# A change to a kernel

A Trainium2 kernel in raw Bass. Each change is traced through the code before it is run; then its result is given, and at the end why.

## The inputs

From the reference program:

~~~python
D_MODEL = 1024
BATCH = 1
SEQ = 512
DEPTH = 2
N_MEM = 256
GROUP_WIDTH = 512
D_MIX = 4 * GROUP_WIDTH
NORM_EPS = 1e-6
RET_HEADS = 4
RET_HEAD_DIM = 128
RET_CHUNK = 128
ROPE_BASE = 10000.0
SSD_HEADS = 8
SSD_HEAD_DIM = 64
SSD_GROUPS = 2
SSD_STATE = 128
SSD_CONV = 4
SSD_CHUNK = 128
SSD_BC = SSD_GROUPS * SSD_STATE
SSD_CONV_DIM = GROUP_WIDTH + 2 * SSD_BC
SSD_NORM_GROUP = GROUP_WIDTH // SSD_GROUPS
DT_MIN = 1e-3
DT_MAX = 1e-1
A_INIT_MIN = 1.0
A_INIT_MAX = 16.0
SB_HEADS = 4
SB_HEAD_DIM = 128
SB_BLOCK = 128
MEM_HEADS = 4
MEM_HEAD_DIM = 128
IN_SIZES = (GROUP_WIDTH, GROUP_WIDTH, GROUP_WIDTH, GROUP_WIDTH,
            SSD_CONV_DIM, GROUP_WIDTH, SSD_HEADS,
            GROUP_WIDTH, GROUP_WIDTH, GROUP_WIDTH, GROUP_WIDTH,
            GROUP_WIDTH, GROUP_WIDTH)
D_IN = sum(IN_SIZES)
D_FF = 2816
D_POOL = 256
POOL_WINDOWS = (2, 4, 8, 16)
POOL_GROUP = D_POOL // len(POOL_WINDOWS)
D_CONV = 256
CONV_WIDTH = 3
NA_HEADS = 8
NA_HEAD_DIM = 64
GRID_W = 64
def setup_inputs(seed=0):
    out = dict(first_inputs(seed))
    for name, value in second_inputs(seed + 1).items():
        if name != "x":
            out[name + "_2"] = value
    return out
def setup_inputs(seed=0):
    import zlib
    import numpy as np
    out = dict(_drawn_inputs(seed))
    spreads = {}
    factors = {'d_skip': 4.763,
     'ssd_norm_g': 3.315,
     'mem_norm_g': 8.0,
     'pool_scale_2': 2.943,
     'rpb_2': 8.0}
    for name, (base, spread) in spreads.items():
        noise = np.random.default_rng([zlib.crc32(name.encode()), seed]).standard_normal(out[name].shape)
        drawn = base * np.exp(spread * noise) if base else spread * noise
        out[name] = jnp.asarray(drawn.astype(out[name].dtype))
    for name, factor in factors.items():
        out[name] = (out[name] * factor).astype(out[name].dtype)
    return out
~~~

## The kernel

This version passes the check below. Parts that the changes do not touch are left out, as marked.

~~~python
from contextlib import ExitStack
from itertools import chain
import numpy as np
import concourse.bass as bass
from concourse import mybir
F32 = mybir.dt.float32
F32R = mybir.dt.float32r
ALU = mybir.AluOpType
ACT = mybir.ActivationFunctionType
AX = mybir.AxisListType
P = 128
DEPTH = 2
SEQ = 512
D = 1024
TILES = SEQ // P
DCH = D // P
N_MEM = 256
GW = 512
HEADS = 4
HD = 128
SSD_H = 8
D_FF = 2816
EPS = 1e-6
LN_EPS = 1e-5
ALPHA = (2.0 * DEPTH) ** 0.25
SCALE = HD ** -0.5
NEG = -1e30
LN_EXP = "natural_log_exp_and_others"
KB = 4
BC = 512
BLOCK1 = 38
BLOCK2 = 82
UNITS1 = 23
READ1 = (0, 1, 2, 3, 4, 5, 12, 13, 6, 7, 10, 11, 8, 9, 14, 15, 16, 17, 20, 21, 18, 19, 22, 23, 24, 25, 26, 27,
         30, 31, 28, 32, 33, 29, 34, 35, 36, 37)
C_H_STEPS = range(1, 33)
UNITS2 = 2 * (11 + 4) + 5 + 2
FF_HALVES = ((6, (4, 4, 4)), (5, (4, 4, 2)))
NA_H = 8
NA_D = 64
GRID_W = 64
NA_R = 8
CONV2 = 256
LOG_G = np.log(1.0 - 2.0 ** (-5.0 - np.arange(HEADS, dtype=np.float32))).astype(np.float32)
RET_DECAY = [float(x) for x in np.exp(np.float32(P) * LOG_G)]
PER_LAYER = dict(
    b_bm=1, b_g=8, b_gc=8, b_raw=1, conv_silu=8, d_bc=4, d_e=4, d_in=4, d_kv=4, d_sc=4, d_skip=4,
    d_st=3, d_t=4, d_y=4, d_yu=4, dt_ab=1, dt_al=1, dt_cs=1, dt_da=1, dt_ex=3, dt_ln=1, dt_p=1,
    dt_row=1, dt_sub=1, dt_t=1, m_log=4, m_nb=4, m_o=4, m_p=16, m_pt=4, m_ptc=4, m_y=4, n_m=32, n_o=32, n_oh=4, n_ol=4, n_p=32,
    n_pn=32, n_s=32, n_t=32, n_tc=32, p_t=2, p_tc=2, p_y=2, perm_hi=1, perm_lo=1, r_kv=3, r_s=4, r_sm=4,
    r_st=12, r_y=4, r_yu=4, ret_ready=1, rot_cos=8, rot_done=8, rot_used=8, rz_t=3, rz_used=3, s_cum=4,
    s_ln=4, s_log=4, s_pv=4, s_pvu=4, s_sp=4, s_w=4, wdt_h=1, wdt_l=1, x_added=4, x_t=4, x_tc=8, y2h=4,
# ... lines 53 to 58 stand in the diff
    inv = f(10000.0) ** (-np.arange(0, HD, 2, dtype=f) / f(HD))
    ang = np.arange(SEQ, dtype=f)[:, None] * inv[None, :].astype(f)
    cos, sin = np.cos(ang).T, np.sin(ang).T
    rot = np.zeros((P, P), f)
    rot[i[64:], i[:64]] = -1.0
    rot[i[:64], i[64:]] = 1.0
    rel = (i[None, :] - i[:, None]).astype(f)
    intra = np.stack([np.where(rel >= 0, np.exp(np.maximum(rel, 0) * g), 0) * f(SCALE) for g in LOG_G], 1)
    xi = np.stack([np.broadcast_to(np.exp((i + 1).astype(f) * g), (P, P)) for g in LOG_G], 1)
    zeta = np.stack([np.exp((P - 1 - i).astype(f) * g) * f(SCALE) for g in LOG_G], 1)
    first = {
        "cos": np.concatenate([cos, cos]), "sin": np.concatenate([sin, sin]), "rot": rot,
        "upto": (i[:, None] <= i[None, :]), "minus_from": -1.0 * (i[:, None] >= i[None, :]), "minus_ones": -np.ones((P, P)),
        "upto_neg": np.where(i[:, None] <= i[None, :], 0, NEG), "before": (i[:, None] < i[None, :]),
        "before_neg": np.where(i[:, None] < i[None, :], 0, NEG),
        "intra": intra.reshape(P, -1), "xi": xi.reshape(P, -1), "zeta": zeta,
    }
    cl = i // NA_R
    def mask(qb, kb):
        c, k = 16 * qb + cl[:, None], 16 * kb + cl[None, :]
        lo = np.clip(c - 8, 0, GRID_W - 16)
        return np.where((k >= lo) & (k < lo + 16), 0, NEG)
    masks = np.stack([mask(0, 0), mask(2, 1), mask(1, 1), mask(1, 2), mask(3, 3)], 1)
    assert (mask(0, 1) == mask(1, 2)).all() and (mask(3, 2) == mask(2, 1)).all() and (mask(2, 2) == mask(1, 1)).all()
    sel = np.zeros((P, NA_R, P))
    for k in range(NA_R):
        sel[k - i % NA_R + 7, k, i] = 1.0
    pool = np.zeros((P, 4, 4, 144))
    t = np.arange(SEQ)
    for g, w in enumerate((2, 4, 8, 16)):
        lo, hi = np.clip(t - w // 2, 0, SEQ), np.clip(t - w // 2 + w, 0, SEQ)
        m = ((t[:, None] >= lo[None]) & (t[:, None] < hi[None])) / (hi - lo)[None].astype(f) - np.eye(SEQ)
        for c in range(4):
            for col in range(144):
                tt = 128 * c + col - 8
                if 0 <= tt < SEQ:
                    pool[:, g, c, col] = m[128 * c:128 * c + 128, tt]
    second = {"masks": masks.reshape(P, -1), "pool": pool.reshape(P, -1)}
    return {"ident": np.eye(P)}, first, second, {"sel": sel.reshape(P, -1)[:15]}
def columns(parts):
    at, out = 0, {}
    for name, a in parts.items():
        out[name] = (at, at + a.shape[1])
        at += a.shape[1]
    return out, at
def build(nc, x_in, mem_in, stream, const0, const1, const2, rows1, conv1, w_dt, ln_rows, pool_w, cols2, rpb, sel_in, out):
    c0, c1, c2, _ = constants()
    _, N0 = columns(c0)
    at1, N1 = columns(c1)
    at2, N2 = columns(c2)
    ctx = ExitStack()
    with ctx:
        def sb(name, shape, dt=F32, on=ctx):
            return on.enter_context(nc.sbuf_tensor(name, shape, dt))
# ... lines 113 to 124 stand in the diff
        rs_r = sb("rs_r", [P, 16])
# ... lines 126 to 132 stand in the diff
        wdt = sb("wdt", [P, 8, 8], on=one)
        wdt_hi = sb("wdt_hi", [P, 8, 8], F32R, on=one)
        wdt_lo = sb("wdt_lo", [P, 8, 8], F32R, on=one)
        fA = sb("fA", [P, 4, 512], on=one)
        fB = sb("fB", [P, 4, 512], on=one)
        tA = sb("tA", [P, 4, 512], on=one)
        tB = sb("tB", [P, 4, 512], on=one)
        mix = sb("mix", [P, 4, 512], on=one)
        y_acc = sb("y_acc", [P, TILES, D], on=one)
        xn = sb("xn", [P, 2, 1024], on=one)
        state = sb("state", [P, 512], on=one)
# ... lines 144 to 163 stand in the diff
            y2_hi = sb("y2_hi", [P, 8, SEQ], F32R, on=over)
            y2_lo = sb("y2_lo", [P, 8, SEQ], F32R, on=over)
        with ExitStack() as over:
            sb("below_y2_lo", [P, 3 * 4 * SEQ + NA_H * 5 * P + 8 * SEQ], on=over)
            ln_rows_t = sb("ln_rows_t", [P, 1024], on=over)
# ... lines 169 to 174 stand in the diff
        conv_out = lnr[:, 0, :]
        shifted = shift_t[:, :].rearrange("p (h k e) -> p h k e", h=8, k=8)
        raw_rows = work[:, 0:1984]
        rpb_rows = poolw[:, :, :].rearrange("p a b -> p (a b)")
        gate_b = work[:, 1920:2944]
        def p_slot(i):
            return work[:, (i % 3) * 384:(i % 3) * 384 + 384]
        def pt_slot(i):
            return work[:, (3 + i % 2) * 384:(3 + i % 2) * 384 + 384]
        def c1v(name):
            a, b = at1[name]
            return cst[:, a:b]
        def c2v(name):
            a, b = at2[name]
            return cst2[:, a:b]
        I = ident[:, 0:P]
        G = ctx.enter_context(nc.psum_tensor("G", [P, 4, 512], F32))
        A = ctx.enter_context(nc.psum_tensor("A", [P, 4, 512], F32))
        raw_in = [sem("raw_in0"), sem("raw_in1")]
        hi_done = sem("hi_done")
        lo_done = sem("lo_done")
        blk_used = sem("blk_used")
        g_done = [sem(f"g_done{i}") for i in range(3)]
        g_free = [sem(f"g_free{i}") for i in range(4)]
        const_in, x_loaded, out_done = sem("const_in"), sem("x_loaded"), sem("out_done")
        const1_in = sem("const1_in")
        const2_in = sem("const2_in")
        stage = {}
        def st(name):
            if name not in stage:
                stage[name] = sem(name)
            return stage[name]
        landed = {n: sem(n) for n in "row_in pre_g_in mem_g_in conv_in wdt_in mem_in ln_in poolw_in col2_in rpb_in sel_in shift_in lnt_in".split()}
        def param(eng, l, name, k=1, per=1):
            eng.wait_ge(landed[name], l * (16 * per) + 16 * k)
        for n in ("perm_hi perm_lo row_used ln_bias ln_z ln_t ln_c tp v_done v_hi v_lo x_res y_scaled x_added rs_in rs_out act_chain dve_chain "
                  "tr_src tr_done tr_hi tr_lo "
                  "ff_hi ff_lo "
                  "m_log m_nb m_p m_pt m_ptc m_o m_y "
                  "rot_done rot_used rot_cos ret_ready rz_t rz_used r_s r_sm r_y r_kv r_yu r_st "
                  "s_log s_ln s_sp s_cum s_w s_pv s_pvu "
                  "conv_silu x_t x_tc dt_p dt_ab dt_ln dt_da dt_cs dt_sub dt_ex dt_al wdt_h wdt_l "
                  "dt_row dt_t d_skip d_in d_kv d_bc d_t d_e d_sc d_y d_yu d_st "
                  "b_g b_gc b_bm b_raw p_t p_tc p_y z_y y2h y2l n_s n_m n_p n_pn n_t n_tc n_o n_oh n_ol").split():
            st(n)
        S = stage
        def so_far(l, name):
            return l * PER_LAYER[name]
        def bcast(ap, shape):
            return ap.to_broadcast(shape)
        block = ctx.enter_context(nc.Block())
        def perm_view(ap):
            return ap.rearrange("p (r c) -> p c r", c=GRID_W)
        @block.sync
        def _(sp):
            order = [l * BLOCK1 + i for l in range(DEPTH) for i in READ1]
            order += range(DEPTH * BLOCK1, DEPTH * (BLOCK1 + BLOCK2))
            for i, b in enumerate(order):
                s = i % 2
                sp.wait_ge(lo_done, i + 1)
                sp.dma_start(raw[:, s, :, :].rearrange("p k n -> p (k n)"), stream[b:b + 1].rearrange("o p n -> (o p) n")).then_inc(raw_in[s], 16)
            for t in range(TILES):
                sp.wait_ge(S["x_res"], 4 * (3 * DEPTH - 1) + t + 1)
                sp.dma_start(out[0, t * P:t * P + P, :], x[:, t, :]).then_inc(out_done, 16)
            sp.wait_ge(out_done, 16 * TILES)
        @block.tensor
        def _(pe):
            mm = nc.tensor.matmul
            pe.sem_inc(blk_used, 2)
            class Pos:
                pair, off, ubase, u = 0, 0, 0, 0
            def gemm_steps(kbs, jobs, operand_ready=None, fine=False):
                c = 0
                for b, nk in enumerate(kbs):
                    s = Pos.off % 2
                    pe.wait_ge(lo_done, 2 * Pos.pair + Pos.off + 3)
                    if operand_ready:
                        operand_ready(c + nk)
                    for n, (bank, emits) in enumerate(jobs):
                        if b == 0:
# ... lines 255 to 277 left out
            def feat(bank, hi, lo, col, n=SEQ, at=0, own_start=True):
# ... lines 279 to 286 left out
            def tok(bank, hi, lo, tile, col=0, n=BC, at=0, own_start=True):
                o = G[:, bank, at:at + n]
                def emit(c, wh, wl, start, stop):
                    a, b = hi[:, c, tile * P:tile * P + P], lo[:, c, tile * P:tile * P + P]
                    k = dict(skip_group_check=True) if n < BC else {}
# ... lines 292 to 295 left out
            def feat4(n=SEQ):
# ... lines 297 to 303 left out
            def out_steps():
                return gemm_steps((4,), [(o, [tok(o, mixT_hi, mixT_lo, o)]) for o in range(4)])
            def features_and_turns(start, late=None):
                steps = feature_steps()
                advance(steps, start)
                for t in range(TILES):
# ... lines 310 to 336 left out
            def gemm_token_halves(L, jobs):
# ... lines 338 to 342 left out
                for p in range(2):
                    for b in range(2):
# ... lines 345 to 348 left out
                        for n, (bank, emits) in enumerate(jobs[p]):
# ... lines 350 to 352 left out
                            for e, emit in enumerate(emits):
                                for k in range(KB):
                                    last = emit(4 * b + k, w_hi[:, s, k, :], w_lo[:, s, k, :], b == 0 and k == 0,
                                                b == 1 and k == KB - 1)
# ... lines 357 to 365 left out
            def gemm_last_half(kbs, order, hi, lo, between):
# ... lines 367 to 371 left out
                emits = [tok(t, hi, lo, t) for t in range(TILES)]
# ... lines 373 to 402 left out
            def mem_attention():
                results_read()
                fill = chain(feature_steps(), token_steps())
                for q in range(TILES):
# ... lines 407 to 414 left out
                    pm = sA[:, 0:1024]
# ... lines 416 to 421 left out
                    for h in range(HEADS):
                        for k in range(2):
                            last = mm(A[:, 0, h * P:h * P + P], sB[:, (2 * h + k) * P:(2 * h + k + 1) * P],
# ... lines 425 to 427 left out
            def retention():
# ... lines 429 to 446 left out
                for c in range(TILES):
# ... lines 448 to 452 left out
                    if c < 3:
                        if c:
                            pe.wait_ge(S["r_st"], so_far(l, "r_st") + 4 * c)
                        for h in range(HEADS):
                            last = mm(A[:, 2, h * P:h * P + P], sB[:, c * 512 + h * P:c * 512 + h * P + P],
# ... lines 458 to 463 left out
                    for h in range(HEADS):
                        last = mm(A[:, 1, h * P:h * P + P], xn[:, 0, h * P:h * P + P], tA[:, c, h * P:h * P + P],
                                  start=True, stop=(c == 0))
                        if c:
                            last = mm(A[:, 1, h * P:h * P + P], sA[:, h * 512 + c * P:h * 512 + c * P + P],
# ... lines 469 to 472 left out
            def stick():
# ... lines 474 to 476 left out
                for h in range(HEADS):
                    if h:
                        pe.wait_ge(S["s_w"], so_far(l, "s_w") + h)
                    for i in range(4):
                        n = (4 - i) * P
                        last = mm(flat[:, SB_AT[i]:SB_AT[i] + n], fB[:, h, i * P:i * P + P], fA[:, h, i * P:SEQ],
# ... lines 483 to 487 left out
                    for i in range(4):
                        for k in range(i, 4):
                            w, n = (k - i) * P, (4 - k) * P
                            mm(flat[:, SB_AT[i] + w:SB_AT[i] + w + n], c1v("minus_from" if k == i else "minus_ones"),
                               sB[:, SB_AT[k]:SB_AT[k] + n], start=False, stop=False, skip_group_check=True)
# ... lines 493 to 503 left out
                    for j in range(4):
                        for i in range(j + 1):
                            last = mm(A[:, 3, j * P:j * P + P], sA[:, SB_AT[i] + (j - i) * P:SB_AT[i] + (j - i + 1) * P],
# ... lines 507 to 509 left out
            def ssd():
# ... lines 511 to 521 left out
                for t in range(TILES):
# ... lines 523 to 534 left out
                for c in range(TILES):
# ... lines 536 to 549 left out
                for c in range(TILES):
# ... lines 551 to 566 left out
                    if c < 3:
                        for g in range(2):
                            last = mm(A[:, 1, g * 256:g * 256 + 256], xn[:, c // 2, (c % 2) * 256 + g * P:(c % 2) * 256 + g * P + P],
                                      sA[:, c * 512 + g * 256:c * 512 + g * 256 + 256], start=True, stop=True)
# ... lines 571 to 574 left out
                    for h in range(SSD_H):
                        last = mm(A[:, 3, h * 64:h * 64 + 64], sB[:, 1024 + h * P:1024 + h * P + P],
# ... lines 577 to 579 left out
            def last_out():
                first = out_steps()
                base = N.tr
                for t in range(TILES):
# ... lines 584 to 587 left out
                pe.wait_ge(S["tr_lo"], base + TILES)
                advance(first, 1)
                finished(first)
                tok4(kbs=(4,), hi=mixT_hi, lo=mixT_lo)
# ... lines 592 to 660 left out
            def pool_mixer():
# ... lines 662 to 664 left out
                for ch in range(2):
                    for gg in range(2):
                        g = 2 * ch + gg
                        for c in range(4):
                            lo, hi = max(0, 128 * c - 8), min(SEQ, 128 * c + 136)
                            o = c2v("pool")[:, (4 * g + c) * 144 + lo - (128 * c - 8):(4 * g + c) * 144 + hi - (128 * c - 8)]
                            last = mm(A[64 * gg:64 * gg + 64, ch, lo:hi], work[:, c * 256 + g * 64:c * 256 + g * 64 + 64], o,
                                      start=(c == 0), stop=(c == 3), skip_group_check=True)
                    last.then_inc(S["p_t"], 1)
                for ch in range(2):
                    pe.wait_ge(S["p_tc"], so_far(l, "p_tc") + ch + 1)
                    mm(A[:, 2 + ch, :], poolw[:, ch, :], y2tmp(ch), start=True, stop=True).then_inc(S["p_y"], 1)
            def y2tmp(ch):
                return conv_out[:, ch * 512:ch * 512 + 512]
            def neighbourhood():
# ... lines 680 to 682 left out
                combos = [(h, j) for h in range(NA_H) for j in range(4)]
# ... lines 684 to 752 left out
        def _(act):
# ... lines 754 to 765 left out
            def split(nk=KB):
# ... lines 767 to 769 left out
                fn(w_hi[:, s, 0:nk, :], raw[:, s, 0:nk, :], ACT.Copy).then_inc(hi_done, 1)
# ... lines 771 to 809 left out
            def normed(L, t):
                rsqrt(1, t, preload=False)
                act.wait_ge(S["ln_bias"], 4 * L + t + 1)
                fn(x[:, t, :], x[:, t, :], ACT.Identity, scale=rs_r[:, t:t + 1],
                   bias=nmx[:, 0, t:t + 1]).then_inc(S["ln_z"], 1)
            def normed_operand(L, pair):
                for bank in range(4):
                    act.wait_ge(S["tp"], 8 * L + 4 * pair + bank + 1)
                    v = xT_f[:, 2 * bank:2 * bank + 2, 256 * pair:256 * pair + 256]
                    for i in range(2):
                        c = 2 * bank + i
                        last = fn(v[:, i, :], A[:, bank, 256 * i:256 * i + 256], ACT.Identity,
                                  scale=lnc[:, L, 0, c:c + 1], bias=lnc[:, L, 1, c:c + 1])
# ... lines 823 to 838 left out
            def mem_attention():
                for q in range(TILES):
# ... lines 841 to 852 left out
                    for h in range(HEADS):
                        fn(sA[:, h * 256:h * 256 + 256], A[:, h // 2, (h % 2) * 256:(h % 2) * 256 + 256], ACT.Exp,
# ... lines 855 to 857 left out
                tr_hi(mixT_hi, TILES, 1)
            def stick():
                act.preload_act_table_set(LN_EXP)
                flat = A[:, :, :].rearrange("p b n -> p (b n)")[:, 0:1280]
                for h in range(HEADS):
# ... lines 863 to 865 left out
                    link(fn(sB[:, 0:1280], flat, ACT.Abs))
                    link(fn(sB[:, 0:1280], sB[:, 0:1280], ACT.Exp, scale=-1.0))
                    fn(sB[:, 0:1280], sB[:, 0:1280], ACT.Ln, bias=1.0).then_inc(S["s_ln"], 1)
# ... lines 869 to 871 left out
                    fn(sA[:, 0:1280], flat, ACT.Exp).then_inc(S["s_w"], 1)
# ... lines 873 to 878 left out
                tr_hi(mixT_hi, TILES, 1)
# ... lines 880 to 885 left out
            def ssd():
# ... lines 887 to 903 left out
                for c in range(TILES):
# ... lines 905 to 911 left out
                    fn(sB[:, 0:1024], sB[:, 0:1024], ACT.Exp).then_inc(S["d_e"], 1)
# ... lines 913 to 916 left out
            for l in range(DEPTH):
# ... lines 918 to 939 left out
                tr_hi(mixT_hi, TILES, 1)
# ... lines 941 to 951 left out
                tr_hi(mixT_hi, TILES, 1)
# ... lines 953 to 956 left out
            def ffn(L, bias_rows=None):
                for n, (units, downs) in enumerate(FF_HALVES):
                    for u in range(units):
                        split()
                        for i in range(2):
                            done(i)
                            act.wait_ge(g_free[2 + i], Pos.ubase + Pos.u + 1)
                            fn(work[:, i * 512:i * 512 + 512], G[:, i, :], ACT.Silu).then_inc(g_free[i], 1)
                        for i in range(2):
                            act.wait_ge(g_free[2 + i], Pos.ubase + Pos.u + 2)
                            fn(h_hi[:, 2 * u + i, :], work[:, 1024 + i * 512:1536 + i * 512],
# ... lines 968 to 970 left out
                        if L == 0 and n == 0 and u == 1:
                            act.wait_ge(S["ln_t"], 1)
                            fn(lnc[:, :, :, :].rearrange("p a b c -> p (a b c)"), A[:, 0, 0:48 * DEPTH],
# ... lines 974 to 993 left out
            for l in range(DEPTH):
# ... lines 995 to 1007 left out
                def ub():
                    for b in range(2):
                        done(b)
                        param(act, Pos.l, "shift_in", 16, 16)
                        fn(work[:, b * 512:b * 512 + 512], G[:, b, :], ACT.Copy).then_inc(g_free[b], 1)
# ... lines 1013 to 1030 left out
                for ch in range(2):
                    act.wait_ge(S["p_y"], so_far(l, "p_y") + ch + 1)
                    fn(y2_hi[:, 4 + ch, :], A[:, 2 + ch, :], ACT.Copy, scale=col2[:, ch, 3:4]).then_inc(S["y2h"], 1)
                combos = [(h, j) for h in range(NA_H) for j in range(4)]
                def exps(i):
# ... lines 1036 to 1039 left out
                    fn(w, w, ACT.Exp, bias=nmx[:, 0, i:i + 1], accum_out=nmx[:, 1, i:i + 1]).then_inc(S["n_p"], 1)
# ... lines 1041 to 1060 left out
                for b in range(2):
                    done(b)
                    fn(work[:, b * 512:b * 512 + 512], G[:, b, :], ACT.Copy).then_inc(g_free[b], 1)
# ... lines 1064 to 1074 left out
        def _(dve):
# ... lines 1076 to 1085 left out
            def split(nk=KB):
                s = Pos.off % 2
                dve.wait_ge(hi_done, 2 * Pos.pair + Pos.off + 1)
                tt(w_lo[:, s, 0:nk, :], raw[:, s, 0:nk, :], w_hi[:, s, 0:nk, :].bitcast(F32),
# ... lines 1090 to 1129 left out
            def rms_operand(src, tiles, g, meanwhile, loaded):
# ... lines 1131 to 1134 left out
                rsqrt(tiles, 1.0 / D, EPS)
                loaded()
                for t in range(tiles):
                    stt(out=x_tile(t), in0=src(t), scalar=rs_r[:, t:t + 1], in1=row[:, g:g + D],
# ... lines 1139 to 1145 left out
            def mem_attention():
                for q in range(TILES):
# ... lines 1148 to 1156 left out
                    nc.vector.tensor_copy(sB[:, 0:1024], A[:, 2:4, :].rearrange("p b n -> p (b n)")).then_inc(S["m_ptc"], 1)
# ... lines 1158 to 1163 left out
                dve.wait_ge(S["m_y"], so_far(l, "m_y") + TILES)
# ... lines 1165 to 1169 left out
            def low(t):
                dve.wait_ge(S["tr_hi"], N.tr + 1)
                tt(mixT_lo[:, :, t * P:t * P + P], A[:, N.tr % 4, :].rearrange("p (c t) -> p c t", c=4),
                   mixT_hi[:, :, t * P:t * P + P].bitcast(F32), ALU.subtract).then_inc(S["tr_lo"], 1)
                N.tr += 1
            def mixed(prepare=None):
                for t in range(TILES):
# ... lines 1177 to 1180 left out
                for t in range(TILES):
# ... lines 1182 to 1191 left out
            def last_out(finish):
                for t in range(TILES):
# ... lines 1194 to 1196 left out
                low(TILES - 1)
# ... lines 1198 to 1208 left out
            def retention():
# ... lines 1210 to 1220 left out
                for c in range(3):
                    dve.wait_ge(S["rz_t"], so_far(l, "rz_t") + c + 1)
                    ins = tt(sB[:, c * 512:c * 512 + 512].rearrange("p (h n) -> p h n", h=4),
# ... lines 1224 to 1228 left out
                for h in range(HEADS):
                    link(tt(sA[:, h * 512:h * 512 + 512].rearrange("p (c n) -> p c n", c=4),
                            fA[:, h, :].rearrange("p (c n) -> p c n", c=4),
                            xi[:, h:h + 1, :].to_broadcast([P, 4, P]), ALU.mult))
                for c in range(TILES):
# ... lines 1234 to 1266 left out
            def stick():
                flat = A[:, :, :].rearrange("p b n -> p (b n)")[:, 0:1280]
                E = sB[:, 0:1280]
                for h in range(HEADS):
# ... lines 1271 to 1274 left out
                    for i in range(4):
                        e = sB[:, SB_AT[i]:SB_AT[i] + P]
# ... lines 1277 to 1305 left out
            def ssd():
# ... lines 1307 to 1332 left out
                for c in range(TILES):
# ... lines 1334 to 1338 left out
                def weighted(c):
                    f2 = fA[:, c, :].rearrange("p (h n) -> p h n", n=64)
                    link(tt(f2, tA[:, c, :].rearrange("p (h n) -> p h n", n=64), per_head(dl[:, 8 * c:8 * c + 8]), ALU.mult))
                    if c < 3:
                        link(tt(sA[:, c * 512:c * 512 + 512].rearrange("p (h n) -> p h n", n=64), f2,
                                per_head(small[:, 8, 8 * c:8 * c + 8]), ALU.mult))
                def gated_squares(c):
                    m = mix[:, c, :]
                    link(tt(m, m, tB[:, c, :], ALU.mult))
                    for g in range(2):
                        v = m[:, g * 256:g * 256 + 256]
                        link(nc.vector.tensor_tensor_reduce(out=sB[:, 512 + g * 256:768 + g * 256], in0=v, in1=v, scale=1.0,
# ... lines 1351 to 1354 left out
                for c in range(TILES):
# ... lines 1356 to 1359 left out
                    t = sB[:, 0:1024].rearrange("p (h n) -> p h n", n=P)
# ... lines 1361 to 1367 left out
                    for g in range(2):
                        ins = tt(sB[:, 1024 + g * 512:1536 + g * 512].rearrange("p (h n) -> p h n", n=P),
                                 sB[:, g * 512:g * 512 + 512].rearrange("p (h n) -> p h n", n=P),
                                 A[:, 2, g * P:g * P + P].unsqueeze(1).to_broadcast([P, 4, P]), ALU.mult)
                    ins.then_inc(S["d_sc"], 1)
                    m, part = mix[:, c, :], sB[:, 0:512]
# ... lines 1374 to 1409 left out
            for l in range(DEPTH):
# ... lines 1411 to 1442 left out
                rsqrt(4, 1.0 / D, EPS)
                for t in range(4):
                    stt(out=y_acc[:, t, :], in0=y_acc[:, t, :], scalar=rs_r[:, t:t + 1], in1=row[:, POST_G:POST_G + D],
# ... lines 1446 to 1478 left out
            def scaled(t):
                newton(1, t)
                stt(out=nmx[:, 0, t:t + 1], in0=mean_var[:, t, 0:1], scalar=-1.0, in1=rs_r[:, t:t + 1],
# ... lines 1482 to 1488 left out
            def residual(L, t):
# ... lines 1490 to 1493 left out
                link(tt(x[:, t, :], x[:, t, :], lnr[:, 0, :], ALU.mult))
                tt(x[:, t, :], x[:, t, :], lnr[:, 1, :], ALU.add).then_inc(S["x_res"], 1)
# ... lines 1496 to 1520 left out
            def ffn(L, before=None):
                for n, (units, downs) in enumerate(FF_HALVES):
                    for u in range(units):
                        split()
                        for i in range(2):
                            done(2 + i)
                            dve.wait_ge(g_free[i], Pos.ubase + Pos.u + 2)
                            ins = tt(work[:, 1024 + i * 512:1536 + i * 512], work[:, i * 512:i * 512 + 512],
                                     G[:, 2 + i, :], ALU.mult)
                            ins.then_inc(g_free[2 + i], 1)
                        for i in range(2):
                            N.ff += 1
                            dve.wait_ge(S["ff_hi"], N.ff)
                            tt(h_lo[:, 2 * u + i, :], work[:, 1024 + i * 512:1536 + i * 512],
# ... lines 1535 to 1549 left out
            for l in range(DEPTH):
# ... lines 1551 to 1564 left out
                for h in range(NA_H):
# ... lines 1566 to 1581 left out
                for ch in range(2):
                    dve.wait_ge(S["y2h"], so_far(l, "y2h") + ch + 1)
                    stt(out=y2_lo[:, 4 + ch, :], in0=A[:, 2 + ch, :], scalar=col2[:, ch, 3:4], in1=y2_hi[:, 4 + ch, :].bitcast(F32),
                        op0=ALU.mult, op1=ALU.subtract).then_inc(S["y2l"], 1)
                combos = [(h, j) for h in range(NA_H) for j in range(4)]
                def biased(i):
# ... lines 1588 to 1601 left out
                    link(nc.vector.tensor_reduce(nmx[:, 2, i:i + 1], w, AX.X, ALU.max))
                    ts(nmx[:, 0, i:i + 1], nmx[:, 2, i:i + 1], -1.0, None, ALU.mult).then_inc(S["n_m"], 1)
                def normed(i):
# ... lines 1605 to 1607 left out
                    link(nc.vector.reciprocal(nmx[:, 3, i:i + 1], nmx[:, 1, i:i + 1]))
                    w = p_slot(i)[:, 0:n]
                    ts(w, w, nmx[:, 3, i:i + 1], None, ALU.mult).then_inc(S["n_pn"], 1)
# ... lines 1611 to 1624 left out
                z = [work[:, b * 512:b * 512 + 512] for b in range(2)]
# ... lines 1626 to 1631 left out
                for b in range(2):
                    o = conv_out[:, b * 512:b * 512 + 512]
                    gb = gate_b[:, b * 512:b * 512 + 512]
                    link(ts(o, z[b], col2[:, b, 1:2], None, ALU.mult))
                    link(stt(out=o[:, 1:], in0=z[b][:, 0:511], scalar=col2[:, b, 0:1], in1=o[:, 1:], op0=ALU.mult, op1=ALU.add))
                    link(stt(out=o[:, 0:511], in0=z[b][:, 1:], scalar=col2[:, b, 2:3], in1=o[:, 0:511], op0=ALU.mult, op1=ALU.add))
# ... lines 1638 to 1649 left out
        def _(pool):
# ... lines 1651 to 1653 left out
            def load_mem_gain(l):
                pool.dma_start(row[:, MEM_G:MEM_G + D], rows1[bass.ds(l, 1), MEM_G:MEM_G + D].to_broadcast([P, D])
                               ).then_inc(landed["mem_g_in"], 16)
            def load_pre_gain(l):
                pool.dma_start(row[:, PRE_G:PRE_G + D], rows1[bass.ds(l, 1), PRE_G:PRE_G + D].to_broadcast([P, D])
# ... lines 1659 to 1662 left out
            for l in range(DEPTH):
# ... lines 1664 to 1681 left out
                for c in range(TILES):
# ... lines 1683 to 1693 left out
                    nc.gpsimd.tensor_tensor(x[:, t, :], x[:, t, :], y_acc[:, t, :], ALU.add).then_inc(S["x_added"], 1)
            pool.wait_ge(S["x_added"], 4 * DEPTH)
            pool.dma_start(cst2[:, :], const2).then_inc(const2_in, 16)
            pool.dma_start(ln_rows_t[0:48 * DEPTH, 0:P],
                           ln_rows.rearrange("l i (c p) -> (l i c) p", p=P)).then_inc(landed["lnt_in"], 16)
            for l in range(DEPTH):
                def load_ln(i):
                    pool.dma_start(lnr[:, :, :].rearrange("p a b -> p (a b)"),
                                   ln_rows[bass.ds(l, 1), i, :].to_broadcast([P, 2 * D])).then_inc(landed["ln_in"], 16)
# ... lines 1703 to 1707 left out
                pool.dma_start(col2[:, :, :].rearrange("p a b -> p (a b)"),
# ... lines 1709 to 1712 left out
                pool.dma_start(poolw[:, :, :].rearrange("p a b -> p (a b)"),
# ... lines 1714 to 1723 left out
def weight_stream(v):
    out = []
    def add(w, col, rows=None):
        r0, r1 = rows or (0, w.shape[0])
        for r in range(r0, r1, KB * P):
            b = w[r:min(r + KB * P, r1), col:col + BC]
            b = b.reshape(-1, P, BC).transpose(1, 0, 2)
            if b.shape[1] < KB:
                b = np.concatenate([b, np.zeros((P, KB - b.shape[1], BC), b.dtype)], axis=1)
            out.append(b.reshape(P, KB * BC))
    for l in range(DEPTH):
        w, wo, kv = v["w_in"][l], v["w_out"][l], v["w_mem_kv"][l]
        def mixer(cols, first_row):
            for c in cols:
                add(w, c)
            for half in range(2):
                add(wo, half * BC, (first_row, first_row + GW))
# ... lines 1741 to 1746 left out
    for l in range(DEPTH):
        def ffn(name):
            g, u, d = (v[f"{name}_w_{p}_2"][l] for p in ("gate", "up", "down"))
            gu = np.stack([g.reshape(D, 11, 256), u.reshape(D, 11, 256)], axis=2).reshape(D, -1)
            at = 0
            for units, downs in FF_HALVES:
                for i in range(at, at + units):
                    add(gu, i * BC)
                for half in range(2):
                    add(d, half * BC, (at * 256, (at + units) * 256))
                at += units
        ffn("ffn1")
        for c in (0, 2, 3, 4, 1):
            add(v["w_in_2"][l], c * BC)
        wo = v["w_out_2"][l]
        for half in range(2):
            add(wo, half * BC, (2 * CONV2, D))
            add(wo, half * BC, (0, 2 * CONV2))
        ffn("ffn2")
    return np.stack(out)
def kernel(**inputs):
# ... lines 1768 to 1778 left out
    ln_rows = np.stack([v["ln_g_2"], v["ln_b_2"]], axis=2).reshape(DEPTH, 3, 2 * D)
# ... lines 1780 to 1785 left out
    rpb = v["rpb_2"].transpose(0, 2, 1, 3).reshape(DEPTH, 15, NA_H * 31)
# ... lines 1787 to 1792 left out
    out = nc.dram_tensor("out_0", (1, SEQ, D), F32, kind="ExternalOutput").ap()
# ... lines 1794 to 1796 left out
~~~

## The check

Each version is built for the chip and then run in the instruction-level simulator with its race detector on. The run must end, and the outputs must be finite and agree with the reference within bounds. A version can fail by a data race, a semaphore race, a deadlock, NaN or inf, wrong values, a read of memory that it has not written, or a refusal by the build. The simulator fills memory that was never written with NaN and refuses most reads of bytes that still belong to an earlier tile.

## Change 1, to the kernel above

~~~diff
--- before.py
+++ after.py
@@ -53,6 +53,7 @@
     y2l=4, y_scaled=4, z_y=2)
 PRE_G, POST_G, MEM_G, SSD_G, DT_B, A_LOG, D_SKIP = 0, 1024, 2048, 3072, 3584, 3592, 3600
 ROW1 = 3608
+BELOW_X = 28164
 def constants():
     f = np.float32
     i = np.arange(P)
@@ -113,12 +114,10 @@
         def sem(name):
             return ctx.enter_context(nc.semaphore(name))
         ident = sb("ident", [P, N0])
-        x = sb("x", [P, TILES, D])
         xT_hi = sb("xT_hi", [P, DCH, SEQ], F32R)
         with ExitStack() as over:
             xT_f = sb("xT_f", [P, DCH, SEQ], on=over)
         xT_lo = sb("xT_lo", [P, DCH, SEQ], F32R)
-        raw = sb("raw", [P, 2, KB, BC])
         w_hi = sb("w_hi", [P, 2, KB, BC], F32R)
         w_lo = sb("w_lo", [P, 2, KB, BC], F32R)
         rs_v = sb("rs_v", [P, 16])
@@ -126,7 +125,16 @@
         rs_t = sb("rs_t", [P, 16])
         stats = sb("stats", [P, 16, 6])
         mean_var = sb("mean_var", [P, 16, 2])
+        with ExitStack() as over:
+            sb("below_x", [P, BELOW_X], on=over)
+            x = sb("x", [P, TILES, D], on=over)
+            raw = sb("raw", [P, 2, KB, BC], on=over)
         one = ExitStack()
+        with ExitStack() as over:
+            sA = sb("sA", [P, 2048], on=over)
+            sB = sb("sB", [P, 2048], on=over)
+        mixT_hi = sb("mixT_hi", [P, 4, SEQ], F32R, on=one)
+        mixT_lo = sb("mixT_lo", [P, 4, SEQ], F32R, on=one)
         cst = sb("cst", [P, N1], on=one)
         row = sb("row", [P, ROW1], on=one)
         conv = sb("conv", [P, 8, 5], on=one)
@@ -144,20 +152,8 @@
         mk = y_acc[:, 0, :].rearrange("p (h n) -> p h n", h=4)
         mem_t = fA[:, :, :].rearrange("p c n -> p (c n)").rearrange("p (t d) -> p t d", t=2)
         small = sb("small", [P, 12, 32], on=one)
-        with ExitStack() as over:
-            sA = sb("sA", [P, 2048], on=over)
-            sB = sb("sB", [P, 2048], on=over)
-        mixT_hi = sb("mixT_hi", [P, 4, SEQ], F32R, on=one)
-        mixT_lo = sb("mixT_lo", [P, 4, SEQ], F32R, on=one)
         one.close()
         two = ExitStack()
-        lnr = sb("lnr", [P, 2, D], on=two)
-        cst2 = sb("cst2", [P, N2], on=two)
-        work = sb("work", [P, 3072], on=two)
-        poolw = sb("poolw", [P, 2, P], on=two)
-        col2 = sb("col2", [P, 2, 4], on=two)
-        nmx = sb("nmx", [P, 4, 32], on=two)
-        lnc = sb("lnc", [P, 3 * DEPTH, 2, 8], on=two)
         with ExitStack() as over:
             qkv = sb("qkv", [P, 3 * 4 * SEQ], on=over)
             bm = sb("bm", [P, NA_H, 5, P], on=over)
@@ -169,6 +165,13 @@
             shift_t = sb("shift_t", [P, 3072], on=over)
         h_hi = sb("h_hi", [P, 12, SEQ], F32R, on=two)
         h_lo = sb("h_lo", [P, 12, SEQ], F32R, on=two)
+        lnr = sb("lnr", [P, 2, D], on=two)
+        cst2 = sb("cst2", [P, N2], on=two)
+        work = sb("work", [P, 3072], on=two)
+        poolw = sb("poolw", [P, 2, P], on=two)
+        col2 = sb("col2", [P, 2, 4], on=two)
+        nmx = sb("nmx", [P, 4, 32], on=two)
+        lnc = sb("lnc", [P, 3 * DEPTH, 2, 8], on=two)
         two.close()
         qp, kp, vp = (qkv[:, i * 2048:i * 2048 + 2048].rearrange("p (c t) -> p c t", c=4) for i in range(3))
         sel = work[:, 2048:3072]
~~~

### Trace

1. Hunks in order.
   - Hunk 1 adds `BELOW_X = 28164`.
   - Hunk 2 takes `x` and `raw` out of the lower stack.
   - Hunk 3 puts `x` and `raw` over a released filler `below_x`, and moves `sA`/`sB` and `mixT_hi`/`mixT_lo` to the bottom of `one`.
   - Hunk 4 removes those four from the end of `one`, and removes `lnr`, `cst2`, `work`, `poolw`, `col2`, `nmx`, `lnc` from the bottom of `two`.
   - Hunk 5 puts those seven after `h_lo`.
   - No semaphore, PSUM bank, instruction or shape changes; only SBUF addresses do.

2. Space at the top, in floats per partition. The lower stack is ident 128, xT_hi 4096, xT_lo 4096, w_hi 4096, w_lo 4096, then rs_v, rs_r and rs_t 48, stats 96, mean_var 32: 16688. `x` starts at 16688 + 28164 = 44852 and `raw` ends at 44852 + 8192 = 53044. That is 212176 bytes. The Trainium skill's SBUF page gives about 208 KiB usable, about 212,800 bytes, so about 600 bytes remain.

3. Does `one` run into `x`, now that the filler is released?
   - N1: cos 512, sin 512, seven 128-wide tables 896, intra 512, xi 512, zeta 4 = 2948.
   - Running sum: mixT pair 4096, cst 7044, row 10652, conv 10692, three wdt 10884, fA, fB, tA, tB and mix 21124, y_acc 25220, xn 27268, state 27780, small 28164.
   - The end equals `BELOW_X`, so `x` begins exactly where `small` ends. A 32-byte rounding would add 4 floats on both sides alike.

4. `sA`/`sB` against `mixT_hi`/`mixT_lo`: each is 2048 floats, and the pair still shares one 4096-float span, sA on mixT_hi and sB on mixT_lo. The aliasing is the same as before the move.

5. Does `two` reach `x`? h_hi and h_lo take 6144 each = 12288. Then lnr 2048 -> 14336, cst2 -> 17280 (N2 = 640 masks + 2304 pool = 2944), work 3072 -> 20352, poolw 20608, col2 20616, nmx 20744, lnc 20840. That is below 28164, so `x` and `raw` are clear.

6. Inside `two`, how tall are the overlays that `h_hi`/`h_lo` replace? Offsets from the base of `two`:
   - First overlay: qkv 0–6144, bm 6144–11264 (8·5·128 = 5120), y2_hi 11264–15360, y2_lo 15360–19456.
   - Second overlay: filler 6144+5120+4096 = 15360, then ln_rows_t 15360–16384, then shift_t 16384–19456.
   - Both are released by their `over` stack before `h_hi` is placed. The persistent pair reserves only 12288 of those 19456 floats.
   - Formerly the seven small buffers (8552 floats) lay below the overlays and nothing lay above, so the extra 7168 floats hit nothing live in `two`. Now the seven buffers start at 12288.

7. The resulting overlaps:
   - lnr 12288–14336 lies on y2_hi chunks 2 to 5.
   - cst2 14336–17280 lies on y2_hi chunks 6 and 7, the first part of y2_lo, all of ln_rows_t and the start of shift_t.
   - work 17280–20352 lies on y2_lo and shift_t.

8. Which access meets this first? After `pool.wait_ge(S["x_added"], 4 * DEPTH)` the queue issues `pool.dma_start(cst2[:, :], const2).then_inc(const2_in, 16)`, and directly after it `pool.dma_start(ln_rows_t[0:48 * DEPTH, 0:P], ...).then_inc(landed["lnt_in"], 16)`. The second writes partitions 0–95, floats 15360–15488. On cst2 that is columns 1024–1152, inside the pool table. The first writes the same bytes.

9. Does anything order those two writes? No wait on `const2_in` stands between the two printed lines. The Trainium skill's DMA page says two DMAs through one engine or queue are not ordered and that only a completion semaphore gives that order; nothing orders DMAs across the 16 engines. Both transfers are thus in flight onto the same bytes: a write-write race that does not depend on a long delay elsewhere.

10. Remaining places, briefly. `fn(y2_hi[:, 4 + ch, :], A[:, 2 + ch, :], ...)` writes 13312–14336, which is `lnr[:, 1, :]`. The attention and convolution results would also destroy cst2 masks and pool columns. cst2 is loaded once before the layer loop, so layer 1 would read spoiled tables. `conv_out = lnr[:, 0, :]` also shares bytes with y2_hi chunks 2 and 3. These would give wrong values or further races even if the first pair happened to land in a lucky order. The waits around shift_t's load are left out, so that pair is not judged.

11. Forecast: the first half should run as before, since `one` fits exactly under `x`. The move of the seven buffers above `h_lo` ignores that the overlays are 7168 floats taller than the h pair. The first fault met is the unordered pair of DMA writes to cst2 and ln_rows_t, present on every schedule; corrupted tables and gains come later. A data race is expected, with wrong values the next most likely report.

Verdict before the run: it fails with a data race (chance of passing: 3 in 100).

### Result

The version failed with a data race.

~~~text
RaceCondition: Single-core race (core 0)
WRITE(ln_rows_t) without proper synchronization with prior op WRITE(cst2) that updates const2_in to 16, but this WRITE only waited on const2_in >= 0. Both are SDMA packets (numbered per (queue, engine) ring, over the whole run, in the order their producers registered them): prior is packets on SWDGE queue 0 (qPoolDynamic) engines 0,1,2,3,4,5,6,7,8,9,10,11,12,13,14,15 (#14 on engine 0); current is packets on SWDGE queue 0 (qPoolDynamic) engines 0,1,2,3,4,5,6,7,8,9,10,11,12,13,14,15 (#15 on engine 0): the two DMAs spray these bytes over their engines differently (or the simulator does not know w [cut]
Prior Instruction I-22158 :  PL DMACopy wait:S[x_added]>=8 out=[dt.float32@cst2_set:[[2944, 128], [1, 2944]]] in=[dt.float32@in_const2_set:[[2944, 128], [1, 2944]]] queue=qPoolDynamic mode=Copy oob_is_err=True cce_op=AluOpType.bypass single_packet=False ant_dge_precooked=False  update:S[const2_in]+=16
Current Instruction I-22159 :  PL DMACopy out=[dt.float32@ln_rows_t_set:[[1024, 96], [1, 128]]] in=[dt.float32@in_ln_rows_set:[[128, 96], [1, 128]]] queue=qPoolDynamic mode=Copy oob_is_err=True cce_op=AluOpType.bypass single_packet=False ant_dge_precooked=False  update:S[lnt_in]+=16
~~~

## Trying a fix

Steps 8 and 9 found it: I-22158 writes `cst2`, I-22159 writes `ln_rows_t`, packets #14 and #15, `const2_in` waited for only to 0; the message is cut after the spray clause. Step 6's 7168 floats must stay reserved, clearing step 7's other overlaps too.

~~~diff
--- before.py
+++ after.py
@@ -166,4 +166,5 @@
         h_hi = sb("h_hi", [P, 12, SEQ], F32R, on=two)
         h_lo = sb("h_lo", [P, 12, SEQ], F32R, on=two)
+        sb("above_h", [P, 3 * 4 * SEQ + NA_H * 5 * P + 2 * 8 * SEQ - 2 * 12 * SEQ], on=two)
         lnr = sb("lnr", [P, 2, D], on=two)
         cst2 = sb("cst2", [P, N2], on=two)
~~~

The filler is 7168 floats, so `lnr` starts at 19456, where both overlays end, and `lnc` ends at 28008, below `BELOW_X`. The top of SBUF is unchanged. The new risk is reuse across phases: `cst2` at 21504 to 24448 lies inside `y_acc`, whose last reads are counted by `x_added`; `lnr`, `work` and the small buffers lie on `mix`, `y_acc`, `xn`, `state` and `small`. Waits in left-out lines likely order those, so a pass is likely. Chance of passing: 86 in 100.

The patched version passed the check.

The run confirms that the reserved span cures the overlap; the patched version was not run on a chip. Every move of the change stays, and no wait is added. What it gives up is room: 156 floats remain between `lnc` and `BELOW_X`. The forecast's ordering of the reuse on `mix`, `xn`, `state` and `small` rested on left-out waits. The check met no fault there, but no run tested that placement alone.

## Why change 1 failed

The deciding rule is in the Trainium skill's DMA page: the writes of two DMAs on one queue are not ordered, and a wait on the first one's completion semaphore is what orders them. Before the change the same adjacent DMAs were protected by disjoint bytes, because `cst2` lay below the overlays. On a chip, whichever transfer lands last overwrites part of either the pool table or the staged layer-norm rows.

The trace in hindsight. The forecast was right. Steps 6 to 9 decided it, and they hold. The recounts agree: `small` ends at 28164, `raw` at 53044 floats or 212176 bytes, and the seven buffers total 8552. The result settles the overlap and the missing order. Step 10's overlap of `y2_hi` chunks 4 and 5 with `lnr[:, 1, :]` follows from printed lines, and the patched version lacks it; its effect was not seen in a run. Step 10's claim that attention and convolution results spoil `cst2` rested on left-out writes.

To carry over. When buffers are stacked above a region that released overlays share, compute the end of the tallest overlay, not only of the last persistent tensor. A buffer whose contents must survive while an overlay is in use has to lie outside that overlay. Unordered writes to shared bytes are a race, and ordered writes would still destroy data that is needed later.
